# A change to a kernel

A Trainium2 kernel in Tile. Each change is traced through the code before it is run; then its result is given, and at the end why.

## The inputs

From the reference program:

~~~python
D_MODEL = 1024
BATCH = 1
SEQ = 512
DEPTH = 1
CTX_LEN = 256
GRID_W = 64
D_MIX = D_MODEL
D_CONV = D_MIX // 2
D_RWKV = D_MIX - D_CONV
RWKV_HEAD = 64
RWKV_HEADS = D_RWKV // RWKV_HEAD
W_LORA = 64
A_LORA = 64
G_LORA = 128
N_DIR = 2
D_FF = ((8 * D_MODEL // 3 + 127) // 128) * 128
PROJ = 3 * D_CONV + 3 * D_RWKV + W_LORA + A_LORA + G_LORA
RMS_EPS = 1e-6
GN_EPS = 64e-5
DECAY_SCALE = math.exp(-0.5)
MIX_WIDTH = D_MODEL
HG_HEADS = 4
HG_DK = 128
HG_DV = 128
HG_KEY_WIDTH = HG_HEADS * HG_DK
HG_VAL_WIDTH = HG_HEADS * HG_DV
HG_CHUNK = 64
ATT_HEADS = 8
ATT_KV_HEADS = 2
ATT_GROUP = ATT_HEADS // ATT_KV_HEADS
ATT_HD = 64
ATT_Q_WIDTH = ATT_HEADS * ATT_HD
ATT_KV_WIDTH = ATT_KV_HEADS * ATT_HD
WINDOW = 128
ATT_BLOCK = 128
HG_COLS = 2 * HG_KEY_WIDTH + 2 * HG_VAL_WIDTH
ATT_COLS = ATT_Q_WIDTH + 2 * ATT_KV_WIDTH
IN_COLS = HG_COLS + ATT_COLS
D_FF_2 = 2816
CONV_W = 3
EPS = 1e-6
_drawn_inputs = setup_inputs
def setup_inputs(seed=0):
    out = dict(first_inputs(seed))
    for name, value in second_inputs(seed + 1).items():
        if name != "x":
            out[name + "_2"] = value
    return out
def setup_inputs(seed=0):
    import zlib
    import numpy as np
    out = dict(_drawn_inputs(seed))
    spreads = {}
    factors = {'ctx': 3.706,
     'c_ctx': 8.0,
     'rw_w_up': 3.573,
     'rw_k_k': 8.0,
     'rw_k_a': 5.677,
     'rw_ln_g': 3.886,
     'rw_ln_b': 8.0,
     'ffn_conv_b': 8.0,
     'b_attn_2': 3.978,
     'hg_norm_w_2': 5.973,
     'sinks_2': 8.0,
     'norm_ffn_w_2': 3.902,
     'conv_b_2': 5.795,
     'final_norm_w_2': 2.865}
    for name, (base, spread) in spreads.items():
        noise = np.random.default_rng([zlib.crc32(name.encode()), seed]).standard_normal(out[name].shape)
        drawn = base * np.exp(spread * noise) if base else spread * noise
        out[name] = __import__('jax').numpy.asarray(drawn.astype(out[name].dtype))
    for name, factor in factors.items():
        out[name] = (out[name] * factor).astype(out[name].dtype)
    return out
~~~

## The kernel

This version passes the check below. Parts that the changes do not touch are left out, as marked.

~~~python
# ... lines 1 to 5 stand in the diff
from concourse import mybir
F32 = mybir.dt.float32
F32R = mybir.dt.float32r
I32 = mybir.dt.int32
AF = mybir.ActivationFunctionType
ALU = mybir.AluOpType
AX = mybir.AxisListType
PSUM = bass.MemoryType.PSUM
P = 128
NX = 512
NC_ = 256
NT = NX + NC_
KD = 8
FF = 22
CDEC = math.exp(-0.5)
VEC = {}
# ... lines 22 to 36 left out
def lay(I):
# ... lines 38 to 40 left out
    def chan(a):
        a = np.asarray(a).reshape(-1, a.shape[-1])
        r, n = a.shape
# ... lines 44 to 76 left out
    o["whi"] = np.ascontiguousarray(g["w_in_2"][0][:, 1024:1536].reshape(4, 2, P, 512).transpose(0, 2, 1, 3))
# ... lines 78 to 97 left out
    tri = np.zeros((P, 8, P), f)
    ss, tt = np.arange(P)[:, None], np.arange(P)[None, :]
    for l in range(7):
        m = 64 >> l
        tri[:, l] = (ss // (2 * m) == tt // (2 * m)) & (ss % (2 * m) < m) & (tt % (2 * m) >= m)
    tri[:, 7] = ss == tt
# ... lines 104 to 110 stand in the diff
        if self.dbg_ is not None:
            self.dbg_(name, ap)
    def v(self, name, i=0, n=1):
        o, _ = VEC[name]
        return self.vec[:, o + i:o + i + n]
# ... lines 116 to 118 left out
    def wsplit(self, ap, kc, n, sub=None):
        nc = self.nc
        sub = sub or kc
        his, los = [], []
        for i in range(0, kc, sub):
            m = min(sub, kc - i)
            w = self.wp.tile([P, m, n], F32, tag="w", name="w", bufs=self.wbufs)
            nc.sync.dma_start(out=w, in_=ap[:, i:i + m, :])
            hi = self.wp.tile([P, m, n], F32R, tag="whi", name="whi", bufs=self.wsbufs)
            lo = self.wp.tile([P, m, n], F32R, tag="wlo", name="wlo", bufs=self.wsbufs)
            self.split(hi, lo, w)
            his.append(hi)
            los.append(lo)
        return lambda k: (his[k // sub][:, k % sub, :], los[k // sub][:, k % sub, :])
    def mm3(self, out, terms, first=True, last=True):
        nc = self.nc
        n = len(terms)
        for i, (lh, ll, rh, rl) in enumerate(terms):
            nc.tensor.matmul(out, lh, rh, start=(first and i == 0), stop=False)
            nc.tensor.matmul(out, lh, rl, start=False, stop=False)
            nc.tensor.matmul(out, ll, rh, start=False, stop=(last and i == n - 1))
    def psax(self, n=512, name="px"):
        return self.ps.tile([P, n], F32, tag="ax", name=name, bufs=self.axbufs)
    def psmm(self, n=512, name="pm"):
        return self.ps.tile([P, n], F32, tag="mm", name=name, bufs=self.mmbufs)
    def split(self, hi, lo, src):
        self.nc.scalar.activation(out=hi, in_=src, func=AF.Copy)
        self.nc.vector.tensor_tensor(out=lo, in0=src, in1=hi.bitcast(F32), op=ALU.subtract)
    def rsqrt_bc(self, acc, T, inv_n, eps, pool, tag="rs"):
        nc = self.nc
        nj = T // P
# ... lines 150 to 153 left out
        nc.vector.tensor_scalar(out=m, in0=s, scalar1=inv_n, scalar2=eps, op0=ALU.mult, op1=ALU.add)
        r = pool.tile([P, nj], F32, tag=tag + "r", name="nr", bufs=2)
        nc.gpsimd.tensor_tensor(out=r, in0=m, in1=self.mhalf[:, 0:nj], op=ALU.pow)
        d = pool.tile([P, nj, P], F32, tag=tag + "d", name="nd", bufs=1)
        nc.vector.tensor_tensor(out=d, in0=self.c("ident").unsqueeze(1).to_broadcast([P, nj, P]), in1=r.unsqueeze(2).to_broadcast([P, nj, P]), op=ALU.mult)
# ... lines 159 to 172 stand in the diff
            yield
        nc.scalar.activation(out=row, in_=pm, func=AF.Copy)
        pt = ps.tile([P, P], F32, tag=pstag, name="adat", bufs=psbufs)
        nc.tensor.transpose(pt, row, self.c("ident"))
        ab = self.v("ada_b", 4 * q, 4)
        nc.vector.tensor_tensor(out=self.mod[:, 4 * q:4 * q + 4, :], in0=pt.rearrange("p (j i) -> p j i", i=32)[:, :, 0:2], in1=ab.unsqueeze(2).to_broadcast([P, 4, 2]), op=ALU.add)
    def pool(self, es, name, **k):
        return es.enter_context(self.tc.tile_pool(name=name, bufs=1, reuse_waits="tile", **k))
    def psum(self, es, name, side="left"):
        return self.pool(es, name, space=PSUM, side=side)
    def build(self):
        tc = self.tc
        with ExitStack() as es:
            self.dr = es.enter_context(tc.tile_pool(name="dr", bufs=1, space=bass.MemoryType.DRAM))
            p0 = self.p0 = self.pool(es, "p0", side="left")
# ... lines 188 to 194 left out
            with ExitStack() as er:
                r0 = self.r0 = self.pool(er, "r0", side="left")
                self.vt = r0.tile([P, 6, 512], F32, name="vt")
                self.lin = [r0.tile([P, NT], F32R, name=f"lin{i}") for i in range(2)]
                self.sg = r0.tile([P, NX], F32, name="sg")
                self.rD, self.kD, self.kkD = [[self.dr.tile([P, n], F32, name=f"{t}D{j}") for j in range(4)] for t, n in (("r", NX), ("k", NT), ("kk", NT))]
                st = lambda p, name, shape: p.tile([P] + shape, F32, name=name)
                KB = [st(r0, f"KB0{d}", [12, 2, 64]) for d in range(2)]
                KR = [st(r0, f"KR0{d}", [1280]) for d in range(2)]
                XT0, XT1 = self.XT0, _ = st(r0, "XT0", [24, 64]), zxb[:, 5:8, :].rearrange("p a (b c) -> p (a b) c", c=64)
                self.sets = [{"KB": KB, "KR": KR, "XT": (XT0, XT1, XT0, None)[j]} for j in range(4)]
                hc = [r0.tile([P, 6, NC_], F32R, tag=f"KB1{d}", name="hc", bufs=1) for d in range(2)]
                hc.append(r0.tile([P, 5, NC_], F32R, tag="KR10", name="hc", bufs=1))
                hc = [t[:, i, :] for t in hc for i in range(t.shape[1])]
                self.hc = [hc[:KD], hc[KD:2 * KD]]
                self.hb, self.kah, self.rkh = st(r0, "hb", [16]), st(r0, "kah", [2, 4]), st(r0, "rkh", [4, 2])
# ... lines 211 to 226 left out
    def sets1(self):
        r0 = self.r0
        KB = [r0.tile([P, 12, 2, 64], F32, tag=f"KB1{d}", name=f"KB1{d}", bufs=1) for d in range(2)]
        KR = [r0.tile([P, 1280], F32, tag=f"KR1{d}", name=f"KR1{d}", bufs=1) for d in range(2)]
        for j in (1, 3):
            self.sets[j].update(KB=KB, KR=KR)
    def t3(self, name, tag):
        return self.pp.tile([P, 780], F32, tag=tag, name=name, bufs=1)[:, 0:NT]
    def proj(self):
        nc, A, r1, p0 = self.nc, self.A, self.r1, self.p0
# ... lines 237 to 239 left out
        cc = self.pp.tile([P, KD, 2], F32, tag="bo", name="cc", bufs=2)
        nc.sync.dma_start(out=cc, in_=A["cc"])
        for k in range(KD):
            e = nc.scalar if k % 2 else nc.sync
            e.dma_start(out=xT[1][k], in_=A["cT"][:, k, :])
            e.dma_start(out=xT[0][k], in_=A["xT"][:, k, :])
        nc.scalar.dma_start(out=self.cst[:, 0:na], in_=A["cst"][:, 0:na])
        nc.scalar.dma_start(out=self.vec, in_=A["vec"])
        nc.scalar.dma_start(out=self.cst[:, na:], in_=A["cst"][:, na:])
        nc.gpsimd.memset(self.mhalf, -0.5)
        nc.gpsimd.memset(self.scz, 0.0)
        th = self.pp.tile([P, KD, 2], F32, tag="bo", name="th", bufs=2)
        nc.scalar.activation(out=th, in_=cc, func=AF.Tanh, scale=0.5)
        nc.vector.tensor_scalar(out=th, in0=th, scalar1=0.5, scalar2=0.5, op0=ALU.mult, op1=ALU.add)
        nc.vector.tensor_tensor(out=self.scz[:, :, 0:2], in0=th, in1=cc, op=ALU.mult)
        ht = [f"h{t}{k}" for k in range(KD) for t in ("hi", "lo")]
        slots = [r1.tile([P, 1, 512], F32, tag=t, name="adaw", bufs=1) for t in ht]
        k4 = lambda t: [t[:, i * 512:(i + 1) * 512].unsqueeze(1) for i in range(t.shape[1] // 512)]
        slots += [self.vt[:, i:i + 1, :] for i in range(6)]
        slots += k4(self.XT0.rearrange("p a b -> p (a b)")) + k4(self.sets[0]["KR"][0]) + k4(self.sets[0]["KR"][1])
# ... lines 260 to 266 stand in the diff
        for kc in range(KD):
            sq = self.t3("sq", "cs" if kc % 2 else "ta") if kc else acc
            for i in range(2):
                nc.scalar.activation(out=sq[:, C[i]], in_=xT[i][kc], func=AF.Square)
            if kc:
                nc.vector.tensor_tensor(out=acc, in0=acc, in1=sq, op=ALU.add)
        bcc, _ = self.rsqrt_bc(acc[:, 0:NC_], NC_, 1.0 / 1024, 1e-6, self.pp)
        bcx, _ = self.rsqrt_bc(acc[:, NC_:NT], NX, 1.0 / 1024, 1e-6, self.pp)
        for kc in range(KD):
            for i, bc in enumerate((bcx, bcc)):
                nc.vector.tensor_tensor(out=xT[i][kc], in0=xT[i][kc], in1=bc, op=ALU.mult)
        hhi = [[None] * KD, self.hc[0]]
        hlo = [[None] * KD, self.hc[1]]
        G = self.pp.tile([P, KD, 2], F32, tag="bo", name="G", bufs=2)
        for kc in range(KD):
            if kc % 4 == 0:
                ks = slice(kc, kc + 4)
                nc.vector.scalar_tensor_tensor(out=G[:, ks], in0=self.mod[:, 8 + kc:12 + kc], scalar=1.0, in1=self.v("norm1", kc, 4).unsqueeze(2).to_broadcast([P, 4, 2]), op0=ALU.add, op1=ALU.mult)
            hhi[0][kc], hlo[0][kc] = (r1.tile([P, NX], F32R, tag=f"h{t}{kc}", name="h" + t, bufs=1) for t in ("hi", "lo"))
            for i in range(2):
                g, sh = G[:, kc, i:i + 1], self.mod[:, kc, i:i + 1]
                nc.scalar.activation(out=hhi[i][kc], in_=xT[i][kc], func=AF.Identity, scale=g, bias=sh)
                nc.vector.tensor_scalar(out=xT[i][kc], in0=xT[i][kc], scalar1=g, scalar2=sh, op0=ALU.mult, op1=ALU.add)
                nc.vector.tensor_tensor(out=hlo[i][kc], in0=xT[i][kc], in1=hhi[i][kc].bitcast(F32), op=ALU.subtract)
        for t in (self.BK, self.AKD, *(t["XT"] for t in self.sets[:2])):
            nc.gpsimd.memset(t, 0.0)
        def tile_of(u, x=True, c=True):
            w = self.wsplit(A["win"][u], KD, P, 4)
            out = []
            for on, i, n in ((x, 0, NX), (c, 1, NC_)):
                if on:
                    pm = self.psmm(n)
                    self.mm3(pm, [(*w(k), hhi[i][k], hlo[i][k]) for k in range(KD)])
                    out.append(pm)
            return out
        px, pc = tile_of(24)
# ... lines 303 to 348 left out
        for j in range(4):
            px, = tile_of(12 + j, c=False)
            step()
            rt = self.zx[j]
# ... lines 353 to 356 left out
        for _ in self.prep(0):
            pass
        pv = [self.psmm() for _ in range(4)] + [self.psax() for _ in range(2)]
        for i in range(4):
            w = self.wsplit(A["wv"][i], 2, 512, 1)
            for tb in range(6):
                g, t0 = (1, tb * P) if tb < 2 else (0, tb * P - NC_)
                self.mm3(pv[tb], [(hhi[g][2 * i + a][:, t0:t0 + P], hlo[g][2 * i + a][:, t0:t0 + P], *w(a)) for a in range(2)], i == 0, i == 3)
        for tb in range(6):
            nc.scalar.activation(out=self.vt[:, tb, :], in_=pv[tb], func=AF.Copy)
        self.sets1()
        self.todo = self.prep(1)
# ... lines 369 to 372 left out
        for j in range(4):
            t = self.zx[j]
            pcc, = tile_of(4 + j, c=False)
            nc.scalar.activation(out=t, in_=pcc, func=AF.Copy)
# ... lines 377 to 381 left out
            nc.scalar.activation(out=t, in_=u[:, 0:NX], func=AF.Copy, scale=self.v("conva", j))
            for i in (1, 2):
                nc.vector.scalar_tensor_tensor(out=t, in0=u[:, i:i + NX], scalar=self.v("conva", 4 * i + j), in1=t, op0=ALU.mult, op1=ALU.add)
# ... lines 385 to 388 left out
            for _ in range(self.RC):
                next(self.todo, None)
    def consts(self):
# ... lines 392 to 394 left out
        nc.vector.tensor_scalar(out=self.kah[:, 1, :], in0=self.v("ka", 0, 4), scalar1=-0.5, scalar2=1.0, op0=ALU.mult, op1=ALU.add)
        nc.vector.tensor_tensor(out=self.rkh, in0=self.v("rk", 0, 4).unsqueeze(2).to_broadcast([P, 4, 2]), in1=self.c("hind").unsqueeze(1).to_broadcast([P, 4, 2]), op=ALU.mult)
    def rwkv(self, es, ep):
        nc, r2 = self.nc, self.r2
        st = lambda name, shape: r2.tile([P] + shape, F32, name=name)
# ... lines 400 to 405 left out
            nc.gpsimd.memset(t, 0.0)
        todo = self.todo
        for j in range(4):
            if j == 3:
                ep.close()
# ... lines 411 to 417 stand in the diff
                break
            self.chain(j, self.S[j], todo)
            nxt = self.prep(j + 2) if j < 2 else iter(())
            for _ in todo:
                pass
# ... lines 423 to 432 stand in the diff
        S = self.S[j] = dict(ST, PC=[])
        psm = lambda n, name: self.psp.tile([P, n], F32, tag="mm", name=name, bufs=1)
        t3r = lambda name, n=780: pp.tile([P, 780], F32, tag=name, name=name, bufs=1)[:, 0:n]
        kt = pp.tile([P, NT], F32, tag="kt", name="kt", bufs=1)
        kk = pp.tile([P, NT], F32, tag="kk", name="kk", bufs=1)
        rt = pp.tile([P, NX], F32, tag="rt", name="rt", bufs=1)
        nc.sync.dma_start(out=kt, in_=self.kD[j])
        nc.sync.dma_start(out=kk, in_=self.kkD[j])
        nc.sync.dma_start(out=rt, in_=self.rD[j])
        lw = pp.tile([P, 4, P], F32, tag="lw", name="lw", bufs=1)
        nc.sync.dma_start(out=lw, in_=self.A["lora"][:, j])
        lh = pp.tile([P, 4, P], F32R, tag="lh", name="lh", bufs=1)
        nc.scalar.activation(out=lh, in_=lw, func=AF.Copy)
        ll = pp.tile([P, 4, P], F32R, tag="ll", name="ll", bufs=1)
        nc.vector.tensor_tensor(out=ll, in0=lw, in1=lh.bitcast(F32), op=ALU.subtract)
        rk = pp.tile([P, 780], F32, tag="b1", name="rk", bufs=1)[:, 0:NX]
        nc.gpsimd.tensor_tensor(out=rk, in0=rt, in1=kt[:, NC_:NT], op=ALU.mult)
# ... lines 450 to 456 stand in the diff
        AKO = S["AKO"] = pp.tile([P, 24, 32], F32, tag="AKO", name="AKO", bufs=2)
        for d in range(2):
            def lora(i, out, bias):
                for a, b in ((0, NC_), (NC_, NT)):
                    pm = psm(b - a, "pl")
                    nc.tensor.matmul(pm, lh[:, 2 * i + d, :], self.lin[i][:, a:b], start=True, stop=False)
                    nc.tensor.matmul(pm, ll[:, 2 * i + d, :], self.lin[i][:, a:b], start=False, stop=True)
                    nc.scalar.activation(out=out[:, a // 64:b // 64, :], in_=ch(pm), func=AF.Tanh, scale=0.5, bias=bias)
            yield
# ... lines 466 to 472 left out
            yield
            cs = t3r("cs")
            if d == 0:
                nc.vector.tensor_tensor_scan(cs, self.c("scan"), sg, 0.0, ALU.mult, ALU.add)
            else:
                nc.vector.tensor_tensor_scan(cs[:, ::-1], self.c("scan"), sg[:, ::-1], 0.0, ALU.mult, ALU.add)
            c65 = cs.rearrange("p (c t) -> p c t", t=65)
            pi = sg[:, 0:NT]
# ... lines 481 to 487 stand in the diff
            yield
            ta = t3r("ta", NT)
            lora(1, ch(ta), self.hb[:, 8 + 4 * d + j:8 + 4 * d + j + 1])
            kb, kr = ST["KB"][d], ST["KR"][d]
            ks, bs = d, 1 - d
            yield
            b1 = t3r("b1", NT)
            nc.vector.scalar_tensor_tensor(out=b1, in0=ta, scalar=1.0, in1=kk, op0=ALU.add, op1=ALU.mult)
            nc.vector.scalar_tensor_tensor(out=kb[:, :, bs, :], in0=ch(b1), scalar=0.5, in1=ch(pi), op0=ALU.mult, op1=ALU.mult)
            nc.scalar.activation(out=ta, in_=ta, func=AF.Identity, scale=self.kah[:, 0, j:j + 1], bias=self.kah[:, 1, j:j + 1])
            nc.vector.tensor_tensor(out=b1, in0=ta, in1=kt, op=ALU.mult)
            nc.vector.tensor_tensor(out=kb[:, :, ks, :], in0=ch(b1), in1=ch(pi), op=ALU.mult)
            yield
# ... lines 501 to 504 left out
            nc.vector.tensor_tensor(out=krx[:, :, 1, :], in0=ch(rt), in1=inc[:, 4:12, :], op=ALU.mult)
            yield
# ... lines 507 to 514 left out
            for q in range(3):
                yield
# ... lines 517 to 520 left out
                pv = pa.rearrange("p (a t) -> p a t", t=64)
                u = slice(8 * q, 8 * q + 8)
                nc.scalar.activation(out=self.AKD[o:o + 32, u, :], in_=pv[o:o + 32, :, 0:32], func=AF.Copy)
                nc.scalar.activation(out=self.AKD[o + 32:o + 64, u, :], in_=pv[o + 32:o + 64, :, 32:64], func=AF.Copy)
# ... lines 525 to 529 left out
    def inverse(self, j):
        nc, pp = self.nc, self.pp
# ... lines 532 to 537 left out
        for k in range(31):
            if k % 4 == 0:
                yield
# ... lines 541 to 547 left out
        yield
        N = 24
        for o, F in ((64, F1), (0, F2)):
            for q in range(2):
                r = slice(o + 32 * q, o + 32 * q + 32)
                nc.scalar.activation(out=XT[r, 0:N, 32 * q:32 * q + 32], in_=F[r, 0:N, :], func=AF.Copy)
        T = big("T")
        b0, b1 = [slice(o, o + 32) for o in (0, 64)], [slice(o + 32, o + 64) for o in (0, 64)]
        yield
        ps = lambda name: self.psp.tile([P, 16, 32], F32, tag="inv", name=name, bufs=1)
        for p0, p1 in ((0, 16), (16, N)):
            pt = ps("pt")
# ... lines 560 to 562 left out
            for i in range(2):
                nc.scalar.activation(out=T[b1[i], p0:p1, :], in_=pt[b1[i], 0:p1 - p0, :], func=AF.Copy)
        yield
        for p0, p1 in ((0, 16), (16, N)):
            pt = ps("po")
            for p in range(p0, p1):
                nc.tensor.matmul(pt[b1[0], p - p0, :], F1[b1[0], p, :], T[b1[0], p, :], start=True, stop=True)
                nc.tensor.matmul(pt[b0[1], p - p0, :], T[b1[1], p, :], F1[b1[1], p, :], start=True, stop=True)
            nc.scalar.activation(out=XT[b1[0], p0:p1, 0:32], in_=pt[b1[0], 0:p1 - p0, :], func=AF.Copy, scale=-1.0)
# ... lines 572 to 579 stand in the diff
        Y = [r2.tile([P, 4, P], F32, tag=f"Y{d}", name="Y", bufs=2) for d in range(2)]
        chunk = lambda d, g: g if d == 0 else (3 - g if g < 4 else 15 - g)
        cells = {}
        def pair(i, d):
            c0 = min(chunk(d, 2 * i), chunk(d, 2 * i + 1))
            x = c0 >= 4
            W = P if x else 64
            kr, kb = S["KR"][d], S["KB"][d]
            bk, A = self.BKR[d][i % 2], self.AS[d][i % 2]
            o = 256 + (c0 - 4) * P if x else c0 * 64
            src = kr[:, o:o + 2 * W].rearrange("p (c t) -> p c t", c=2)
            ps = self.ps2.tile([P, 2, 2, W], F32, tag="sc", name="psc", bufs=2)
            for h in range(2):
                r = slice(64 * h, 64 * h + 64)
                nc.sync.dma_start(out=bk[r, :, h, 0:W], in_=src[r])
            for c in range(2):
                rhs = bk[:, c, :, 0:W]
                nc.tensor.matmul(ps[:, c], kb[:, c0 + c].rearrange("p a t -> p (a t)"), rhs, start=True, stop=True)
            m = self.c(f"m{d}").bitcast(I32)[:, 0:W]
            nc.vector.copy_predicated(A[:, :, :, 0:W].rearrange("p c h t -> p (c h) t"), m.unsqueeze(1).to_broadcast([P, 4, W]), ps.rearrange("p c h t -> p (c h) t"))
# ... lines 600 to 603 left out
            nc.scalar.activation(out=kt, in_=pt, func=AF.Copy)
            for c in range(2):
                cells[d, c0 + c] = (A[:, c], kt[:, c, :], kr[:, o + c * W:o + c * W + W], W)
        for g in range(12):
# ... lines 608 to 610 left out
            for d in range(2):
                c = chunk(d, g)
                A, KBt, KR, W = cells.pop((d, c))
                x = W == P
                vr, ur = slice(64 * d, 64 * d + 64), slice(64 - 64 * d, 128 - 64 * d)
                VU = self.VU[d][g % 3]
                nc.gpsimd.tensor_copy(out=VU[vr], in_=self.vt[64 * (c % 2):64 * (c % 2) + 64, c // 2, j * P:(j + 1) * P])
                p1 = self.ps2.tile([P, P], F32, tag=f"c1{d}", name="p1", bufs=1)
                S0 = self.S0[d]
                if g:
                    nc.tensor.matmul(p1[0:W], KR, S0, start=True, stop=False)
                for h in range(2):
                    hs = slice(64 * h, 64 * h + 64)
                    nc.tensor.matmul(p1[0:64, hs], A[:, h, 0:64], VU[:, hs], start=(g == 0), stop=(g == 0 or h == 1))
                R = self.R[d][g % 2]
                nc.scalar.activation(out=R[64 - 64 * d:128 - 64 * d], in_=p1[0:64], func=AF.Copy)
                p2 = self.ps2.tile([P, P], F32, tag=f"c2{d}", name="p2", bufs=1)
                for h in range(2):
                    hs = slice(64 * h, 64 * h + 64)
                    nc.tensor.matmul(p2[ur, hs], XT[:, 2 * c + h, :], R[:, hs], start=True, stop=True)
                nc.scalar.activation(out=VU[ur], in_=p2[ur], func=AF.Copy, scale=-1.0)
                if g < 11:
# ... lines 633 to 636 left out
                    for h in range(2):
                        hs = slice(64 * h, 64 * h + 64)
                        nc.scalar.activation(out=S0[hs, hs], in_=p3[hs, hs], func=AF.Copy, scale=S["PC"][d][hs, c:c + 1])
                if x:
                    for h in range(2):
                        hs = slice(64 * h, 64 * h + 64)
# ... lines 643 to 649 stand in the diff
        nc, r2 = self.nc, self.r2
        t2 = lambda name: r2.tile([P, 4, 2, 64], F32, tag="g2", name=name, bufs=3)
        sm = lambda name: r2.tile([P, 4, 2], F32, tag="gs", name=name, bufs=4)
        ys = t2("ys")
        nc.gpsimd.tensor_tensor(out=ys.rearrange("p n h v -> p n (h v)"), in0=Y[0], in1=Y[1], op=ALU.add)
# ... lines 655 to 657 left out
        nc.vector.tensor_reduce(out=m, in_=ys, axis=AX.X, op=ALU.add)
# ... lines 659 to 664 left out
        nc.vector.tensor_reduce(out=v, in_=sq, axis=AX.X, op=ALU.add)
        nc.vector.tensor_scalar(out=v, in0=v, scalar1=1.0 / 64, scalar2=64e-5, op0=ALU.mult, op1=ALU.add)
# ... lines 667 to 670 left out
        nc.gpsimd.tensor_tensor(out=bv, in0=self.vt[:, 2:6, j * P:(j + 1) * P].rearrange("p n (h v) -> p n h v", h=2), in1=bo.unsqueeze(3).to_broadcast([P, 4, 2, 64]), op=ALU.mult)
        z = self.zx[4 + j]
        py = self.ps2.tile([P, 4, P], F32, tag="sc", name="py", bufs=2)
        for i in range(4):
            nc.tensor.transpose(py[:, i, :], yc[:, i].rearrange("p h v -> p (h v)"), self.c("ident"))
        nc.scalar.activation(out=z, in_=py.rearrange("p a b -> p (a b)"), func=AF.Identity, scale=self.v("lng", j), bias=self.v("lnb", j))
        pv = self.ps2.tile([P, 4, P], F32, tag="sc", name="pv", bufs=2)
        for i in range(4):
            nc.tensor.transpose(pv[:, i, :], bv[:, i].rearrange("p h v -> p (h v)"), self.c("ident"))
        nc.vector.tensor_tensor(out=z, in0=pv.rearrange("p a b -> p (a b)"), in1=z, op=ALU.add)
        pg = self.ps2.tile([P, NX], F32, tag="sc", name="pg", bufs=2)
        gup = r2.tile([P, P], F32, tag="gup", name="gup", bufs=1)
        nc.sync.dma_start(out=gup, in_=self.A["gup"][j])
# ... lines 684 to 687 left out
    def tail(self):
        nc, A = self.nc, self.A
        with ExitStack() as es:
            ea = es.enter_context(ExitStack())
            pa = self.pool(ea, "pmix", side="right")
            self.ahi = [pa.tile([P, NX], F32R, name=f"ahi{i}") for i in range(8)]
            self.alo = [pa.tile([P, NX], F32R, name=f"alo{i}") for i in range(8)]
            self.bc = self.wp.tile([P, NX], F32, name="bc")
            self.rt = self.wp.tile([P, 4], F32, name="rt")
# ... lines 697 to 735 left out
    def sumsq(self, acc, x, scale=1.0):
# ... lines 737 to 746 left out
    def out_proj1(self):
        nc = self.nc
        g1, sh = self.mod[:, 16:24, 0], self.mod[:, 24:32, 0]
        G = self.q.tile([P, KD], F32, name="G2")
# ... lines 751 to 762 left out
        H = NX // 2
        for hf in range(2):
# ... lines 765 to 772 left out
            bc, _ = self.rsqrt_bc(acc, H, 1.0 / 1024, 1e-6, self.q)
# ... lines 774 to 808 left out
    def ffn_up1(self):
        nc, u = self.nc, self.A["fup"]
        pms = self.linear_halves([u[0], u[FF], u[1], u[FF + 1]])
        for j in range(FF):
# ... lines 813 to 816 left out
            pv = pms.pop(0) if pms else self.linear(u[FF + j])
            nc.vector.tensor_tensor(out=acc, in0=pv, in1=acc, op=ALU.mult)
            self.split(self.hid[j][0], self.hid[j][1], acc)
    def ffn_up2(self):
        nc = self.nc
        for j in range(FF):
# ... lines 823 to 828 left out
            pv = self.linear(self.A["wu2"][j])
# ... lines 830 to 833 left out
    def out_proj2(self, act):
# ... lines 835 to 843 left out
        bc, _ = self.rsqrt_bc(acc, NX, 1.0 / 1024, 1e-6, self.q)
        nc.scalar.activation(out=self.bc, in_=bc, func=AF.Copy)
    def ffn_down1(self):
# ... lines 847 to 867 left out
        m1, r1, m2, r2 = sm("m1"), sm("r1"), sm("m2"), self.rt
        nc.vector.tensor_scalar(out=m1, in0=s[:, 0:4], scalar1=1.0 / 1024, scalar2=1e-6, op0=ALU.mult, op1=ALU.add)
# ... lines 870 to 872 left out
        nc.vector.tensor_scalar(out=m2, in0=m2, scalar1=1.0 / 1024, scalar2=1e-6, op0=ALU.mult, op1=ALU.add)
# ... lines 874 to 876 left out
        for r in (r2, r1):
# ... lines 878 to 881 left out
            bcs.append(bc)
        nc.scalar.activation(out=self.bc, in_=bcs[0], func=AF.Copy)
# ... lines 884 to 886 left out
    def mixer2(self):
        nc, q, A = self.nc, self.q, self.A
        t512 = lambda name: q.tile([P, NX], F32, name=name)
        tri = q.tile([P, 8, P], F32, name="tri")
        nc.scalar.dma_start(out=tri, in_=A["tri"])
        sinks = q.tile([P, 8], F32, name="sinks")
        nc.scalar.dma_start(out=sinks, in_=A["sinks"])
# ... lines 894 to 896 left out
        e0, e1 = q.tile([P, 4], F32, name="e0"), q.tile([P, 4], F32, name="e1")
        for e, l in ((e0, l0), (e1, l1)):
            nc.vector.tensor_tensor(out=e, in0=l, in1=lm, op=ALU.subtract)
            nc.scalar.activation(out=e, in_=e, func=AF.Exp)
        nc.vector.tensor_tensor(out=e1, in0=e0, in1=e1, op=ALU.add)
# ... lines 902 to 910 stand in the diff
        scaled = lambda u, t: nc.vector.tensor_tensor(out=t, in0=self.linear(win[u]), in1=self.bc, op=ALU.mult)
# ... lines 912 to 921 stand in the diff
            nc.scalar.activation(out=sh[h], in_=sh[h], func=AF.Ln)
            bb = t512(f"b{h}")
# ... lines 924 to 939 stand in the diff
        avt = q.tile([P, 4, P], F32, name="avt")
        def unit_q(h):
            pm = self.linear(win[h])
            nc.vector.scalar_tensor_tensor(out=qg[h], in0=pm, scalar=128.0 ** -0.5, in1=self.bc, op0=ALU.mult, op1=ALU.mult)
        def unit_s(h):
            scaled(12 + h, sh[h])
            t = q.tile([P, NX], F32, tag="th", name="th", bufs=1)
            nc.scalar.activation(out=t, in_=sh[h], func=AF.Tanh, scale=0.5)
            nc.vector.scalar_tensor_tensor(out=sh[h], in0=t, scalar=1.0, in1=sh[h], op0=ALU.add, op1=ALU.mult)
        def unit_a(u, t, i):
            scaled(u, t)
            nc.scalar.activation(out=t, in_=t, func=AF.Identity, bias=self.v("battn", i))
        def unit_k():
            ak = q.tile([P, NX], F32, tag="th", name="ak", bufs=1)
            unit_a(20, ak, 4)
            for g in range(2):
                nc.gpsimd.memset(kz[g], 0.0)
                for e in range(2):
                    nc.gpsimd.tensor_copy(out=kz[g][64 * e:64 * e + 64, e, P:], in_=ak[64 * g:64 * g + 64, :])
        def unit_v():
            av = q.tile([P, NX], F32, tag="th", name="av", bufs=1)
            unit_a(21, av, 5)
            pt = self.ps.tile([P, NX], F32, tag="at", name="avt", bufs=2)
# ... lines 963 to 979 stand in the diff
            self.split(self.ahi[4 + k], self.alo[4 + k], aq[k])
    def hgrn(self, h, qg, kg, b, vt, sh, tri, hgh):
        nc, q = self.nc, self.q
        st = q.tile([P, 4, P], F32, tag="st", name="st", bufs=2)
        nc.gpsimd.memset(st, 0.0)
        tmp = lambda name, tag, n=2: q.tile([P, NX], F32, tag=tag, name=name, bufs=n)
        for l in range(8):
            yield
            if l < 7:
# ... lines 989 to 1000 left out
                nc.vector.tensor_tensor(out=kv[:, :, 0, :], in0=dv[:, :, 0, :], in1=v4(kg)[:, :, 0, :], op=ALU.mult)
                nc.vector.tensor_tensor(out=kv[:, :, 1, :], in0=dv[:, :, 1, :], in1=v4(qg)[:, :, 1, :], op=ALU.mult)
                l_, r_ = qk, qk
            else:
                l_, r_ = kg, qg
            pm = self.ps.tile([P, 4, P], F32, tag="hs", name="hs", bufs=2)
            for c in range(4):
                nc.tensor.matmul(pm[:, c, :], l_[:, c * P:(c + 1) * P], r_[:, c * P:(c + 1) * P], start=True, stop=True)
            nc.vector.copy_predicated(st, tri.bitcast(I32)[:, l:l + 1, :].to_broadcast([P, 4, P]), pm)
        yield
# ... lines 1011 to 1013 left out
        nc.vector.tensor_tensor(out=qe, in0=qg, in1=eb, op=ALU.mult)
# ... lines 1015 to 1020 left out
        nc.vector.tensor_tensor(out=kh, in0=kh, in1=kg, op=ALU.mult)
        pk = self.ps.tile([P, NX], F32, tag="ho", name="pk", bufs=1)
# ... lines 1023 to 1025 left out
        nc.scalar.activation(out=kt, in_=pk, func=AF.Copy)
        yield
        po = self.ps.tile([P, 4, P], F32, tag="po", name="po", bufs=1)
        S = None
        for c in range(4):
            vv = vt[:, c, h * P:(h + 1) * P]
            nc.tensor.matmul(po[:, c, :], st[:, c, :], vv, start=True, stop=(c == 0))
            if c:
                nc.tensor.matmul(po[:, c, :], qe[:, c * P:(c + 1) * P], S, start=False, stop=True)
            if c < 3:
                ps = self.ps.tile([P, P], F32, tag="ho", name="sn", bufs=1)
                nc.tensor.matmul(ps, kt[:, c * P:(c + 1) * P], vv, start=True, stop=True)
                Sn = q.tile([P, P], F32, tag="S", name="S", bufs=3)
                if c:
                    nc.vector.scalar_tensor_tensor(out=Sn, in0=S, scalar=bl[:, c:c + 1], in1=ps, op0=ALU.mult, op1=ALU.add)
                else:
                    nc.scalar.activation(out=Sn, in_=ps, func=AF.Copy)
                S = Sn
        sq = tmp("hsq", "df")
        nc.scalar.activation(out=sq, in_=po.rearrange("p c v -> p (c v)"), func=AF.Square)
        ss = q.tile([P, 4], F32, tag="hss", name="hss", bufs=2)
        nc.vector.tensor_reduce(out=ss, in_=sq.rearrange("p (c v) -> p c v", v=P), axis=AX.X, op=ALU.add)
        nc.vector.tensor_scalar(out=ss, in0=ss, scalar1=1.0 / P, scalar2=1e-6, op0=ALU.mult, op1=ALU.add)
        r = q.tile([P, 4], F32, tag="hr", name="hr", bufs=2)
        nc.gpsimd.tensor_tensor(out=r, in0=ss, in1=self.mhalf[:, 0:4], op=ALU.pow)
        o = q.tile([P, 4, P], F32, tag="ho", name="ho", bufs=2)
        nc.vector.tensor_tensor(out=o, in0=po, in1=r.unsqueeze(2).to_broadcast([P, 4, P]), op=ALU.mult)
        yield
        pt = self.ps.tile([P, NX], F32, tag="ho", name="hot", bufs=1)
# ... lines 1055 to 1065 stand in the diff
            nc.tensor.matmul(ps, aq[:, n * P:(n + 1) * P], kz[:, :, n * P + K0:n * P + 256], start=True, stop=True)
            s = q.tile([P, 2, W], F32, tag="as", name="as", bufs=2)
            mask = self.c("att")[:, K0:256].unsqueeze(1).to_broadcast([P, 2, W])
            nc.vector.scalar_tensor_tensor(out=s, in0=ps, scalar=0.125, in1=mask, op0=ALU.mult, op1=ALU.add)
            sm = lambda name: q.tile([P, 2], F32, tag=name, name=name, bufs=3)
            m, nm, den, es = sm("am"), sm("anm"), sm("aden"), sm("aes")
            nc.vector.tensor_reduce(out=m, in_=s, axis=AX.X, op=ALU.max)
            sk = sinks[:, 2 * j:2 * j + 2]
            nc.vector.tensor_tensor(out=m, in0=m, in1=sk, op=ALU.max)
            nc.vector.tensor_scalar(out=nm, in0=m, scalar1=-1.0, scalar2=None, op0=ALU.mult)
            nc.vector.tensor_tensor(out=es, in0=sk, in1=m, op=ALU.subtract)
            nc.scalar.activation(out=es, in_=es, func=AF.Exp)
            for e in range(2):
                nc.scalar.activation(out=s[:, e, :], in_=s[:, e, :], func=AF.Exp, bias=nm[:, e:e + 1], accum_out=den[:, e:e + 1])
            nc.vector.tensor_tensor(out=den, in0=den, in1=es, op=ALU.add)
# ... lines 1081 to 1099 stand in the diff
        y0, fnw, out = free[0:4], free[4:6], free[8:16]
        for i in range(2):
            nc.scalar.dma_start(out=fnw[i], in_=A["fnw"][:, i * NX:i * NX + NX])
        ss = q.tile([P, 2, 4], F32, name="ss")
        for c in range(2):
# ... lines 1105 to 1108 left out
            for k0 in range(0, FF, 2):
                w = self.wsplit(A["wd2"][c, k0:k0 + 2].rearrange("k p n -> p k n"), 2, NX)
                for t in range(4):
                    ts = slice(t * P, (t + 1) * P)
                    self.mm3(pms[t], [(hid[k0 + a][0][:, ts], hid[k0 + a][1][:, ts], *w(a)) for a in range(2)], False, k0 == FF - 2)
            for t in range(4):
# ... lines 1115 to 1120 left out
                nc.vector.tensor_tensor(out=m, in0=ss[:, 0, t:t + 1], in1=ss[:, 1, t:t + 1], op=ALU.add)
                nc.vector.tensor_scalar(out=m, in0=m, scalar1=1.0 / 1024, scalar2=1e-6, op0=ALU.mult, op1=ALU.add)
                r = q.tile([P, 1], F32, tag="fr", name="fr", bufs=4)
                nc.gpsimd.tensor_tensor(out=r, in0=m, in1=self.mhalf[:, 0:1], op=ALU.pow)
                for i, y in enumerate((y0[t], pms[t])):
                    o = out[2 * t + i]
                    nc.vector.scalar_tensor_tensor(out=o, in0=y, scalar=r, in1=fnw[i], op0=ALU.mult, op1=ALU.mult)
                    nc.sync.dma_start(out=A["out"][t * P:(t + 1) * P, i * NX:i * NX + NX], in_=o)
def kernel(**inputs):
    import concourse.bacc as bacc
    from concourse.bass_utils import run_bass_kernel_spmd
    arrays = lay(inputs)
    nc = bacc.Bacc("TRN2", target_bir_lowering=False, num_devices=1)
    A = {n: nc.dram_tensor("in_" + n, a.shape, F32, kind="ExternalInput").ap() for n, a in arrays.items()}
    A["out"] = nc.dram_tensor("out", (NX, 1024), F32, kind="ExternalOutput").ap()
# ... lines 1136 to 1139 left out
~~~

## The check

Each version is built for the chip and then run in the instruction-level simulator with its race detector on. The run must end, and the outputs must be finite and agree with the reference within bounds. A version can fail by a data race, a semaphore race, a deadlock, NaN or inf, wrong values, a read of memory that it has not written, or a refusal by the build. The simulator fills memory that was never written with NaN and refuses most reads of bytes that still belong to an earlier tile. Tile gives a tile its slot at its first write; tiles of one tag take their slots in the order in which the code first writes them, while other ready work may be reordered; a deadlock over slots is found when the kernel is built. The race detector takes semaphore waits and drains, with what follows from them, as order. Queue order serves between TensorE's matmuls and transposes, except in the row-tile case below; on another engine it does not order a compute instruction's write after an earlier compute instruction's read, whatever the distance. It also counts as data races, when nothing orders them, two engines on one PSUM bank and 32-partition quadrant, reads included; two matmuls from different row tiles of one tiling mode into one bank and quadrant; and two Pool instructions in which different Q7 cores both read or both write the same 16 partitions, the cores being counted from each operand's start partition. A wait on an engine's compute instruction covers its earlier compute instructions. Most reads of SBUF or PSUM bytes last written under another tensor's name are refused, padding included.

## Change 1, to the kernel above

~~~diff
--- before.py
+++ after.py
@@ -1,5 +1,6 @@
 import math
 from contextlib import ExitStack
+from itertools import chain
 import numpy as np
 import concourse.bass as bass
 import concourse.tile as tile
@@ -104,7 +105,10 @@
     o["tri"] = tri
     return o
 class K:
-    RA, RB, RC = 6, 4, 5
+    MU = [i / 18 for i in range(18)]
+    MH = [(2.5 + i * 0.37) / 18 for i in range(45)]
+    MT = [(11.1 + i * 0.23) / 18 for i in range(32)]
+    RA, RB, RC, RD = 6, 4, 5, 2
     def __init__(self, tc, A, dbg=None, stop=99):
         self.tc, self.nc, self.A, self.dbg_, self.stop = tc, tc.nc, A, dbg, stop
     def dbg(self, name, ap):
@@ -159,14 +163,19 @@
         bc = self.psax(T, "nbc")
         nc.tensor.matmul(bc, self.c("ones"), d.rearrange("p a b -> p (a b)"), start=True, stop=True)
         return bc, r
+    def ada_load(self, q, tiles):
+        kc = 0
+        for w in tiles:
+            n = w.shape[1]
+            self.nc.sync.dma_start(out=w, in_=self.A["adaw"][q, :, kc:kc + n, :])
+            kc += n
+        return tiles
     def ada(self, q, tiles, row, ps, pstag, psbufs):
         nc = self.nc
         pm = ps.tile([P, P], F32, tag=pstag, name="adap", bufs=psbufs)
         kc = 0
         for w in tiles:
-            n = w.shape[1]
-            nc.sync.dma_start(out=w, in_=self.A["adaw"][q, :, kc:kc + n, :])
-            for i in range(n):
+            for i in range(w.shape[1]):
                 for j in range(4):
                     nc.tensor.matmul(pm[32 * j:32 * j + 32, :], self.scz[:, kc, :], w[:, i, j * P:(j + 1) * P], start=(kc == 0), stop=(kc == KD - 1))
                 kc += 1
@@ -260,7 +269,7 @@
         slots += [self.wp.tile([P, 1, 512], F32, tag="w", name="adaw", bufs=self.wbufs) for _ in range(32 - len(slots))]
         for i, q in enumerate((2, 0, 3, 1)):
             row = self.t3("adar", "b1")[:, 0:P]
-            for _ in self.ada(q, slots[8 * i:8 * i + 8], row, self.ps, "mm", self.mmbufs):
+            for _ in self.ada(q, self.ada_load(q, slots[8 * i:8 * i + 8]), row, self.ps, "mm", self.mmbufs):
                 pass
         C = (slice(NC_, NT), slice(0, NC_))
         acc = self.t3("acc", "sg")
@@ -411,7 +420,7 @@
                 self.wp = self.pool(es, "wp", side="right")
                 self.mmbufs, self.axbufs, self.wbufs, self.wsbufs = 6, 2, 3, 4
                 with ExitStack() as ea:
-                    todo = self.ada12(self.psum(ea, "psa", side="right"))
+                    todo = self.ada12(4, 12, self.psum(ea, "psa", side="right"), "ad", 2)
                     self.chain(j, self.S[j], todo)
                     for _ in todo:
                         pass
@@ -423,10 +432,20 @@
             for _ in range(self.RA):
                 next(nxt, None)
             todo = nxt
-    def ada12(self, ps):
-        for q in range(4, 12):
-            row = self.wp.tile([P, P], F32, tag="ar", name="adar", bufs=1)
-            yield from self.ada(q, [self.wp.tile([P, 2, 512], F32, tag="w", name="adaw", bufs=self.wbufs) for _ in range(4)], row, ps, "ad", 2)
+    def ada12(self, q0, q1, ps, tag, bufs):
+        tags, n = [("w", self.wbufs), ("whi", self.wsbufs), ("wlo", self.wsbufs)], 0
+        nxt = []
+        for q in range(q0, q1 + 1):
+            now, nxt = nxt, []
+            if q < q1:
+                for _ in range(4):
+                    t, b = tags[n % 3]
+                    n += 1
+                    nxt.append(self.wp.tile([P, 2, 512], F32, tag=t, name="adaw", bufs=b))
+                self.ada_load(q, nxt)
+            if now:
+                row = self.wp.tile([P, P], F32, tag="ar", name="adar", bufs=1)
+                yield from self.ada(q - 1, now, row, ps, tag, bufs)
     def prep(self, j):
         nc, pp = self.nc, self.pp
         ST = self.sets[j]
@@ -450,7 +469,7 @@
         pb = psm(8, "pb")
         for i in range(4):
             nc.tensor.matmul(pb[:, 2 * i:2 * i + 2], rk[:, i * P:(i + 1) * P], self.rkh[:, j, :], start=True, stop=True)
-        bo = pp.tile([P, 4, 2], F32, tag="bo4", name="bo", bufs=4)
+        bo = self.r0.tile([P, 4, 2], F32, tag="bo4", name="bo", bufs=4)
         nc.scalar.activation(out=bo.rearrange("p a b -> p (a b)"), in_=pb, func=AF.Copy)
         S["bo"] = bo
         ch = lambda t: t.rearrange("p (c t) -> p c t", t=64)
@@ -481,7 +500,7 @@
             nc.scalar.activation(out=ch(pi), in_=c65[:, :, lo:lo + 64], func=AF.Exp, scale=0.5 * CDEC)
             nc.scalar.activation(out=cs, in_=cs, func=AF.Exp, scale=-0.5 * CDEC)
             inc, exc = c65[:, :, lo:lo + 64], c65[:, :, d:d + 64]
-            pc = pp.tile([P, 12], F32, tag="pc", name="pc", bufs=8)
+            pc = self.r0.tile([P, 12], F32, tag="pc", name="pc", bufs=8)
             e = 64 * lo
             nc.gpsimd.tensor_copy(out=pc.unsqueeze(2), in_=c65[:, :, e:e + 1])
             S["PC"].append(pc)
@@ -572,8 +591,6 @@
             nc.scalar.activation(out=XT[b0[1], p0:p1, 32:64], in_=pt[b0[1], 0:p1 - p0, :], func=AF.Copy, scale=-1.0)
         if j == 1:
             self.dbg("XT", XT)
-    def rate(self, g):
-        return self.RB
     def chain(self, j, S, todo):
         nc, r2 = self.nc, self.r2
         XT = S["XT"]
@@ -643,7 +660,7 @@
                         nc.tensor.matmul(p1[64:128, hs], A[:, h, 64:128], VU[:, hs], start=False, stop=(h == 1))
                     cx = c - 4
                     nc.scalar.activation(out=Y[d][64 * (cx % 2):64 * (cx % 2) + 64, cx // 2, :], in_=p1[64:128], func=AF.Copy)
-            for _ in range(self.rate(g)):
+            for _ in range(self.RB if j < 3 else self.RD):
                 next(todo, None)
         self.gn(j, Y, S["bo"])
     def gn(self, j, Y, bo):
@@ -902,9 +919,11 @@
         nc.vector.reciprocal(out=e1, in_=e1)
         hgh = q.tile([P, 1], F32, name="hgh")
         nc.vector.tensor_scalar(out=hgh, in0=self.v("hgn"), scalar1=0.5, scalar2=None, op0=ALU.mult)
-        lb, oml = q.tile([P, 4], F32, name="lb"), q.tile([P, 4], F32, name="oml")
-        nc.vector.tensor_tensor(out=lb, in0=e0, in1=e1, op=ALU.mult)
-        nc.vector.tensor_scalar(out=oml, in0=lb, scalar1=-1.0, scalar2=1.0, op0=ALU.mult, op1=ALU.add)
+        hlb, hom, nom = (q.tile([P, 4], F32, name=n) for n in ("hlb", "hom", "nom"))
+        nc.vector.tensor_tensor(out=hlb, in0=e0, in1=e1, op=ALU.mult)
+        nc.vector.tensor_scalar(out=hom, in0=hlb, scalar1=-0.5, scalar2=0.5, op0=ALU.mult, op1=ALU.add)
+        nc.vector.tensor_scalar(out=nom, in0=hom, scalar1=-1.0, scalar2=None, op0=ALU.mult)
+        nc.vector.tensor_scalar(out=hlb, in0=hlb, scalar1=0.5, scalar2=0.5, op0=ALU.mult, op1=ALU.add)
         win = A["win2"]
         kg, b = [], []
         sh = [t512(f"sh{h}") for h in range(4)]
@@ -912,10 +931,10 @@
         for h in range(4):
             f = sh[h]
             scaled(4 + h, f)
-            nc.scalar.activation(out=f, in_=f, func=AF.Sigmoid)
-            nc.vector.tensor_scalar(out=f, in0=f, scalar1=oml[:, h:h + 1], scalar2=lb[:, h:h + 1], op0=ALU.mult, op1=ALU.add)
+            nc.scalar.activation(out=f, in_=f, func=AF.Tanh, scale=0.5)
             k = t512(f"kg{h}")
-            nc.vector.tensor_scalar(out=k, in0=f, scalar1=-1.0, scalar2=1.0, op0=ALU.mult, op1=ALU.add)
+            nc.vector.tensor_scalar(out=k, in0=f, scalar1=nom[:, h:h + 1], scalar2=hom[:, h:h + 1], op0=ALU.mult, op1=ALU.add)
+            nc.vector.tensor_scalar(out=f, in0=f, scalar1=hom[:, h:h + 1], scalar2=hlb[:, h:h + 1], op0=ALU.mult, op1=ALU.add)
             nc.vector.tensor_scalar(out=f, in0=f, scalar1=2.0 ** -64, scalar2=None, op0=ALU.max)
             kg.append(k)
         for h in range(4):
@@ -924,16 +943,7 @@
             for c in range(4):
                 nc.vector.tensor_tensor_scan(bb[:, c * P:(c + 1) * P], self.c("ones"), sh[h][:, c * P:(c + 1) * P], 0.0, ALU.mult, ALU.add)
             b.append(bb)
-        tags = [("mm", 2), ("mm", 2), ("hs", 2), ("hs", 2)]
-        pv = [self.ps.tile([P, NX], F32, tag=t, name="pv", bufs=n) for t, n in tags]
-        for i in range(4):
-            w = self.wsplit(A["whi"][i], 2, NX)
-            for tb in range(4):
-                t0 = tb * P
-                self.mm3(pv[tb], [(self.ahi[2 * i + a][:, t0:t0 + P], self.alo[2 * i + a][:, t0:t0 + P], *w(a)) for a in range(2)], i == 0, i == 3)
         vt = q.tile([P, 4, NX], F32, name="vt2")
-        for tb in range(4):
-            nc.scalar.activation(out=vt[:, tb, :], in_=pv[tb], func=AF.Copy, scale=self.rt[:, tb:tb + 1])
         qg = [t512(f"qg{h}") for h in range(4)]
         aq = [t512(f"aq{j}") for j in range(4)]
         kz = [q.tile([P, 2, P + NX], F32, name=f"kz{g}") for g in range(2)]
@@ -963,17 +973,33 @@
             for i in range(4):
                 nc.tensor.transpose(pt[:, i * P:(i + 1) * P], av[:, i * P:(i + 1) * P], self.c("ident"))
             nc.scalar.activation(out=avt.rearrange("p a b -> p (a b)"), in_=pt, func=AF.Copy)
-        hg = lambda h: self.hgrn(h, qg[h], kg[h], b[h], vt, sh[h], tri, hgh)
-        at = lambda j: self.attn(j, aq[j], kz[j // 2], avt, sinks)
-        unit_q(0)
-        units = [lambda: unit_q(1), lambda: unit_s(0), lambda: unit_q(2), lambda: unit_s(1), lambda: unit_k(), lambda: unit_v(),
-                 lambda: unit_a(16, aq[0], 0), lambda: unit_q(3), lambda: unit_a(17, aq[1], 1), lambda: unit_s(2), lambda: unit_s(3),
-                 lambda: unit_a(18, aq[2], 2), lambda: unit_a(19, aq[3], 3)]
-        for i, g in enumerate((hg(0), hg(1), at(0), hg(2), at(1), hg(3), at(2), at(3))):
-            for s, _ in enumerate(g):
-                if s % 2 == 0 and units:
-                    units.pop(0)()
-        assert not units
+        def units_v2():
+            pv = [self.ps.tile([P, NX], F32, tag=t, name="pv", bufs=2) for t in ("mm", "mm", "at", "at")]
+            for i in range(4):
+                w = self.wsplit(A["whi"][i], 2, NX)
+                for tb in range(4):
+                    t0 = tb * P
+                    self.mm3(pv[tb], [(self.ahi[2 * i + a][:, t0:t0 + P], self.alo[2 * i + a][:, t0:t0 + P], *w(a)) for a in range(2)], i == 0, i == 3)
+                yield
+            for tb in range(4):
+                nc.scalar.activation(out=vt[:, tb, :], in_=pv[tb], func=AF.Copy, scale=self.rt[:, tb:tb + 1])
+        def units():
+            unit_q(0)
+            yield
+            yield from units_v2()
+            for f, *a in ((unit_q, 1), (unit_s, 0), (unit_k,), (unit_v,), (unit_q, 2), (unit_s, 1), (unit_a, 16, aq[0], 0),
+                          (unit_a, 17, aq[1], 1), (unit_q, 3), (unit_s, 2), (unit_a, 18, aq[2], 2), (unit_a, 19, aq[3], 3), (unit_s, 3)):
+                f(*a)
+                yield
+        H = chain(*(self.hgrn(h, qg[h], kg[h], b[h], vt, sh[h], tri, hgh) for h in range(4)))
+        T = self.attn(aq, kz, avt, sinks)
+        todo = sorted([(x, 0) for x in self.MU] + [(x, 1) for x in self.MH] + [(x, 2) for x in self.MT])
+        G = (units(), H, T)
+        for _, i in todo:
+            next(G[i], None)
+        for g in G:
+            for _ in g:
+                pass
         self.dbg("z1", sh[1])
         for k in range(4):
             self.split(self.ahi[k], self.alo[k], sh[k])
@@ -1055,11 +1081,10 @@
         for c in range(4):
             nc.tensor.transpose(pt[:, c * P:(c + 1) * P], o[:, c, :], self.c("ident"))
         nc.vector.scalar_tensor_tensor(out=sh, in0=pt, scalar=hgh, in1=sh, op0=ALU.mult, op1=ALU.mult)
-    def attn(self, j, aq, kz, avt, sinks):
+    def attn(self, aqs, kzs, avt, sinks):
         nc, q = self.nc, self.q
-        g = j // 2
-        for n in range(4):
-            yield
+        def front(j, n):
+            aq, kz = aqs[j], kzs[j // 2]
             K0 = P if n == 0 else 0
             W = 256 - K0
             ps = self.ps.tile([P, 2, W], F32, tag="at", name="as", bufs=2)
@@ -1081,19 +1106,31 @@
             nc.vector.reciprocal(out=den, in_=den)
             for e in range(2):
                 nc.vector.tensor_scalar(out=s[:, e, :], in0=s[:, e, :], scalar1=den[:, e:e + 1], scalar2=None, op0=ALU.mult)
-            nb = W // P
+            return s, W // P
+        def back(j, n, s, nb):
+            g = j // 2
             pt = self.ps.tile([P, 2 * nb, P], F32, tag="at", name="apt", bufs=2)
             for e in range(2):
                 for i in range(nb):
                     nc.tensor.transpose(pt[:, e * nb + i, :], s[:, e, i * P:(i + 1) * P], self.c("ident"))
-            pT = q.tile([P, 2 * nb, P], F32, tag="apT", name="apT", bufs=3)
+            pT = q.tile([P, 2 * nb, P], F32, tag="apT", name="apT", bufs=2)
             nc.scalar.activation(out=pT, in_=pt, func=AF.Copy)
             po = self.ps.tile([P, P], F32, tag="at", name="ao", bufs=2)
             for e in range(2):
                 for i in range(nb):
                     kb = n - nb + 1 + i
                     nc.tensor.matmul(po[64 * e:64 * e + 64, :], avt[:, kb, 64 * g:64 * g + 64], pT[:, e * nb + i, :], start=(i == 0), stop=(i == nb - 1))
-            nc.scalar.activation(out=aq[:, n * P:(n + 1) * P], in_=po, func=AF.Copy)
+            nc.scalar.activation(out=aqs[j][:, n * P:(n + 1) * P], in_=po, func=AF.Copy)
+        last = None
+        for j in range(4):
+            for n in range(4):
+                now = (j, n, *front(j, n))
+                yield
+                if last:
+                    back(*last)
+                    yield
+                last = now
+        back(*last)
     def ffn_down2(self):
         nc, q, A, hid = self.nc, self.q, self.A, self.hid
         free = [self.p2.tile([P, NX], F32, tag=f"a{t}{i}", name="free", bufs=1) for t in "hl" for i in range(8)]
~~~

### Trace

1. Hunks in order.
   - Import of `chain`.
   - Constants `MU` (18 times), `MH` (45), `MT` (32), `RD`.
   - `ada_load` takes the DMAs out of `ada`. The first-layer caller now passes `self.ada_load(...)`.
   - The `ada12` call takes a range, pool, tag "ad" and 2 buffers. Its body prefetches one q ahead over tags `w`, `whi`, `wlo`.
   - `bo` and `pc` move from `pp` to `r0`.
   - `rate` goes; chain uses `RB` or `RD`.
   - `mixer2`: sigmoid becomes tanh, with `hlb`, `hom`, `nom`.
   - The `pv` block moves into `units_v2`, with PSUM tags `mm`, `mm`, `at`, `at`.
   - The interleave becomes a sorted merge of three generators.
   - `attn` becomes one generator with `front` and `back`; `apT` goes from 3 buffers to 2.

2. `ada_load`. Each tile gets `adaw[q, :, kc:kc + n, :]`, and kc advances by n. With n=1 over eight slots, kc runs 0..7; with n=2 over four tiles, it takes 0, 2, 4, 6. `ada` still walks `w.shape[1]` per tile with its own kc, so `start=(kc == 0)` and `stop=(kc == KD - 1)` fall on the same chunks. The bytes match.

3. `ada12` range. At q=4, `now` is empty: four tiles load and nothing yields. At q=5 the next four load, then `ada(q - 1, now, ...)` consumes q=4. At q=12, `q < q1` is false, no load happens and q=11 is consumed. All of 4..11 are done once.

4. Could the slots deadlock? Eight consecutive tiles are live at most (four in `now`, four in `nxt`). With `n % 3`, any eight hold at most three of one tag. `wbufs` is 3 and `wsbufs` is 4. The tile whose slot is reused belongs to a q whose matmuls stand earlier in the code. `tags[n % 3]` closes it. A tile is [P,2,512] F32, 4096 bytes, the same as a `wsplit(..., 2, NX)` half, so the slots do not outgrow that use.

5. `bo` and `pc` in `r0`. There are four `prep` calls, one `bo` and two `pc` each: 4 and 8 tiles against bufs 4 and 8, so no slot is reused. `r0` lies inside `er`, and chain 3 reads them after `ep.close()`, so the longer-lived pool suits them. Growth of `r0` is a few hundred bytes taken from `pp`.

6. Tanh algebra. `hlb` starts as lb. `hom` = 0.5 − 0.5lb, `nom` = −`hom`, then `hlb` becomes 0.5 + 0.5lb after its reader. With t = tanh(x/2), lb + (1−lb)(1+t)/2 = `hlb` + `hom`·t, and 1 − f = `hom` + `nom`·t. `k` reads f before the second `tensor_scalar` overwrites it. Both pointer scalars are F32; the Trainium skill requires of two `[P,1]` scalars in one Vector instruction that they have the same dtype. Values agree.

7. `units()` run by hand, with nexts numbered from 0 at times number/18.
   - 0: `unit_q(0)`.
   - 1 to 4: `units_v2` with i=0..3.
   - 5: the `vt` copies, then `unit_q(1)`.
   - 6: s0. 7: k. 8: v. 9: q2. 10: s1.
   - 11: a16, writing `aq[0]`. 12: a17, writing `aq[1]`.
   - 13: q3. 14: s2.
   - 15: a18, writing `aq[2]`. 16: a19, writing `aq[3]`. 17: s3.

   That is 18, as `MU` has.

8. Do the `at` tiles of `units_v2` collide with attention? They are held from time 1 to time 5. T starts at 11.1, and `unit_v`'s own `at` tile comes at 8. H uses `hs`, `ho` and `po` in that span, and no unit between uses `mm`. Closed by `MT`'s 11.1.

9. H. `hgrn` yields 8 times in the l loop and 3 more, 11 per head; the chain needs 4·11+1 = 45 nexts, as `MH` has. The k-th next (from 1) is at 2.5 + 0.37(k−1).
   - Head 0 reads `vt` at next 11, time 6.2; the copies are at 5. It reads `sh[0]` at next 12, time 6.57; s0 is at 6.
   - Head 1 starts l=0 at next 13, time 6.94; q1 at 5. Its tail is next 23, time 10.64; s1 at 10.
   - Head 2 starts l=0 at next 24, time 11.01; q2 at 9. Its tail is next 34, time 14.71; s2 at 14.
   - Head 3 starts l=0 at next 35, time 15.08; q3 at 13. Its tail is next 45, time 18.78; s3 at 17.

   Every H read follows its writer.

10. T, same method. Next 1 runs `front(0,0)` and yields. Next 2 finds `last` None, sets it, runs `front(0,1)` and yields. Next 3 runs `back(0,0)` and yields. Next 4 runs `front(0,2)`. So next 2k runs the front numbered k (k = 4j + n), and next 2k+1 runs `back` of k−1. There are 31 yields and 32 nexts, matching `MT`. Next m is at 11.1 + 0.23(m−1).

11. Is each `aq[j]` written before its first `front`?
   - j=0: next 1 at 11.1; a16 at 11. Good.
   - j=1: k=4, next 8, 11.1 + 1.61 = 12.71; a17 at 12. Good.
   - j=2: k=8, next 16, 11.1 + 15·0.23 = 14.55; a18 at 15. The reader comes first.
   - j=3: k=12, next 24, 16.39; a19 at 16. Good.

   The j=2 result is checked again: `units` next 14 (14.0) is `unit_s(2)` and next 15 (15.0) is `unit_a(18, aq[2], 2)`. 14.55 sorts between them.

12. What does `front(2,0)` read? `nc.tensor.matmul(ps, aq[:, n * P:(n + 1) * P], kz[:, :, n * P + K0:n * P + 256], ...)` with n=0 reads `aq[2][:, 0:128]`. `aq[2]` is `t512("aq2")`, a fresh tile under its own name. Its printed writers are `unit_a(18, ...)` through `scaled(u, t)`, and `back(2, n)` later still. At trace time no write precedes this matmul, so Tile has no writer to make it wait on; the later `scaled` would be ordered after this read instead. The bytes were never written under that name, and the tile has no slot before its first write.

13. Remaining: `apT` with two buffers. `pT` is written and consumed inside one `back`, so two rotate freely. `as` with bufs=2 holds `s` from front k to back k, with front k+1 between: two live, which fits. `kz[1]` is written at 7, before its first read at 14.55. The old order had `unit_a(18)` run ahead of `at(2)`.

14. Weighing: slots, banks, algebra and the H schedule all close. One fault is certain on every schedule, since it lies in program order: the first QK matmul of attention pair 2 precedes the projection that fills `aq[2]`. Forecast: the version fails with a read of memory that was never written.

Verdict before the run: it reads memory that it has not written, or goes out of bounds (chance of passing: 4 in 100).

### Result

The version read memory that it had not written, or went out of bounds.

~~~text
RuntimeError: Attempt to read data for sbuf tensor aq2_9282 (id: 940) accessed memory that's potentially conflicting with
  - hh12_6492 (line 725, 
~~~

## Trying a fix

Steps 11 and 12 found this fault: tensor `aq2_9282` in the message is `aq[2]`, read by `front(2, 0)` before `unit_a(18, ...)`. The message is cut after line 725, which belongs to `hh12_6492`. The start of `MT` must put next 16 past 15; the other units keep their places.

~~~diff
--- before.py
+++ after.py
@@ -108,5 +108,5 @@
     MU = [i / 18 for i in range(18)]
     MH = [(2.5 + i * 0.37) / 18 for i in range(45)]
-    MT = [(11.1 + i * 0.23) / 18 for i in range(32)]
+    MT = [(11.7 + i * 0.23) / 18 for i in range(32)]
     RA, RB, RC, RD = 6, 4, 5, 2
     def __init__(self, tc, A, dbg=None, stop=99):
~~~

Nexts 1, 8, 16 and 24 of attention move to 11.7, 13.31, 15.15 and 16.99, after the units at 11, 12, 15 and 16. The `MU` and `MH` order is untouched, so `vt`, `qg` and `sh` stay written before use. No tile or byte is added. The remaining risk is a second fault hidden behind this read, such as a race in the new interleave or in the moved prefetch; that weighs little. Chance of passing: 87 in 100.

The patched version passed the check.

The run confirms the new start of `MT` on the simulator, with slots and races; it was not run on a chip. The patch cures the fault: `unit_a(18, ...)` at 15 now comes before next 16 at 15.15. It gives up 0.6 of a step of attention's lead over H, whose last next (18.78) now comes before attention's last (18.83). The other place is the order in `units()`: `aq[2]` at 13, `unit_s(2)` at 14 and `unit_q(3)` at 15 also fit on paper, untried.

## Why change 1 failed

The rule comes from the check's text: most reads of bytes last written under another tensor's name are refused. Tile orders a read after a write only if the write stands earlier in the program, so the merge by times has to place it there. Before the change, the old order ran `unit_a(18, ...)` before `at(2)`.

A chip would be harmed, by the code: the first block's scores for pair 2 would use stale bytes. The output of that block would be wrong too: `back(2, 0)` is next 19, at 15.24, and writes `aq[2][:, 0:128]` from those scores. Not run on a chip.

The trace in hindsight. Steps 11 and 12 decided it: 14.55 against 15, with the right reader and writer. Two steps have false words. Step 8: "H uses `hs`, `ho` and `po` in that span": from 1 to 5, H runs only nexts 1 to 7 (2.5 to 4.72), all in the l loop, so the printed code uses only `hs`; `ho` starts at next 10 (5.83) and `po` at next 11 (6.2). Step 14: "a read of memory that was never written": the message reports a potential conflict with another tensor's bytes; they lack only a write as `aq2`. The pass of the patched version settles the doubts on slots and the H schedule for the simulator.

To carry over. When a fixed-order interleave becomes a merge by numeric times, compute for every tile the time of the write that fills it, of its first read and of every other write to it, for each index and not only the first. Here only `aq[2]` failed, by 0.45 of a step.
